# A change to a kernel

A Trainium2 kernel in raw Bass for eight cores. Each change is traced through the code before it is run; then its result is given, and at the end why.

## The inputs

From the reference program:

~~~python
D_MODEL = 2048
BATCH = 1
SEQ = 16384
DEPTH = 1
MIX_WIDTH = D_MODEL
CONV_WIDTH = D_MODEL // 2
ATTN_WIDTH = MIX_WIDTH - CONV_WIDTH
HEAD_DIM = 64
N_HEADS = ATTN_WIDTH // HEAD_DIM
N_KV_HEADS = 2
GQA_GROUP = N_HEADS // N_KV_HEADS
KV_WIDTH = N_KV_HEADS * HEAD_DIM
CONV_KERNEL = 31
WINDOW = 128
BLOCK = 128
ROPE_THETA = 500000.0
ROTARY_DIM = HEAD_DIM // 4
RMS_EPS = 1e-6
LN_EPS = 1e-5
NEG_INF = -1e30
SPLIT_SIZES = (ATTN_WIDTH, KV_WIDTH, KV_WIDTH, ATTN_WIDTH,
               CONV_WIDTH, CONV_WIDTH, CONV_WIDTH)
IN_COLS = sum(SPLIT_SIZES)
SPLIT_POINTS = tuple(int(v) for v in np.cumsum(SPLIT_SIZES)[:-1])
kernel_name = "hymba_conformer_swa_sink_hybrid"
def setup_inputs(seed: int = 0) -> dict:
    key = jax.random.key(seed)
    ks = jax.random.split(key, 16)
    f32 = jnp.float32
    x = jax.random.normal(ks[0], (BATCH, SEQ, D_MODEL), f32)
    positions = jnp.broadcast_to(jnp.arange(SEQ, dtype=jnp.int32), (BATCH, SEQ))
    pre_norm_g = 1.0 + 0.05 * jax.random.normal(ks[1], (DEPTH, D_MODEL), f32)
    w_in = jax.random.normal(ks[2], (DEPTH, D_MODEL, IN_COLS), f32) * D_MODEL ** -0.5
    b_in = 0.02 * jax.random.normal(ks[3], (DEPTH, IN_COLS), f32)
    sinks = jax.random.normal(ks[4], (DEPTH, N_HEADS), f32)
    w_dw = jax.random.normal(ks[5], (DEPTH, CONV_KERNEL, CONV_WIDTH), f32) * CONV_KERNEL ** -0.5
    b_dw = 0.02 * jax.random.normal(ks[6], (DEPTH, CONV_WIDTH), f32)
    conv_ln_g = 1.0 + 0.05 * jax.random.normal(ks[7], (DEPTH, CONV_WIDTH), f32)
    conv_ln_b = 0.02 * jax.random.normal(ks[8], (DEPTH, CONV_WIDTH), f32)
    w_pw = jax.random.normal(ks[9], (DEPTH, CONV_WIDTH, CONV_WIDTH), f32) * CONV_WIDTH ** -0.5
    b_pw = 0.02 * jax.random.normal(ks[10], (DEPTH, CONV_WIDTH), f32)
    w_out = jax.random.normal(ks[11], (DEPTH, MIX_WIDTH, D_MODEL), f32) * MIX_WIDTH ** -0.5
    b_out = 0.02 * jax.random.normal(ks[12], (DEPTH, D_MODEL), f32)
    post_norm_g = 1.0 + 0.05 * jax.random.normal(ks[13], (DEPTH, D_MODEL), f32)
    return {"x": x, "positions": positions, "pre_norm_g": pre_norm_g, "w_in": w_in, "b_in": b_in,
            "sinks": sinks, "w_dw": w_dw, "b_dw": b_dw, "conv_ln_g": conv_ln_g, "conv_ln_b": conv_ln_b,
            "w_pw": w_pw, "b_pw": b_pw, "w_out": w_out, "b_out": b_out, "post_norm_g": post_norm_g}
~~~

## The kernel

This version passes the check below. Parts that the changes do not touch are left out, as marked.

~~~python
import contextlib
import numpy as np
import concourse.bass as bass
import concourse.mybir as mybir
from concourse.bass_utils import run_bass_kernel_spmd
F32 = mybir.dt.float32
BF16 = mybir.dt.bfloat16
I32 = mybir.dt.int32
U8 = mybir.dt.uint8
U16 = mybir.dt.uint16
ALU = mybir.AluOpType
AF = mybir.ActivationFunctionType
D = 2048
# ... lines 14 to 17 left out
SUP = 1024
# ... lines 19 to 64 left out
def out_steps(s):
    first = [("Y", 0, 0), ("Y", 1, 0), ("Y", 0, 1), ("Y", 1, 1), ("Y", 0, 2), ("Y", 0, 3), ("FIN", 0), ("Y", 1, 2),
             ("Y", 1, 3), ("FIN", 1)]
    if s == 1:
        rest = []
        for j in range(2, 7):
            rest += [("Y", j, n) for n in range(4)] + [("FIN", j)]
        return first + rest + [("LAST", 7)]
# ... lines 73 to 81 stand in the diff
        if st[0] != "Y":
            continue
        if k == 3:
            out.append(("NORM", 1))
        if k in P1_AT:
            t = P1_AT[k]
            if t < 8:
                out.append(("NORM", t + 1))
            if t == 8:
                out.append(("BQ",))
        k += 1
    return out + [("KVW",)]
def build_program():
    nc = bass.Bass("TRN2", target_bir_lowering=False)
    x_ext = nc.dram_tensor("x_ext", [TPC + HALO, D], F32, kind="ExternalInput").ap()
    pos_t = nc.dram_tensor("pos_t", [128, NTIL], I32, kind="ExternalInput").ap()
    w_in = nc.dram_tensor("w_in", [128, 16 * INC], F32, kind="ExternalInput").ap()
    w_out = nc.dram_tensor("w_out", [128, 16 * D], F32, kind="ExternalInput").ap()
    w_pw = nc.dram_tensor("w_pw", [128, 8 * 1024], F32, kind="ExternalInput").ap()
    cpack_d = nc.dram_tensor("cpack", [128, NCP], F32, kind="ExternalInput").ap()
    gpre_d = nc.dram_tensor("gpre_bc", [128, D], F32, kind="ExternalInput").ap()
    gpost_d = nc.dram_tensor("gpost_bc", [128, D], F32, kind="ExternalInput").ap()
    bout_d = nc.dram_tensor("bout_bc", [128, D], F32, kind="ExternalInput").ap()
    bqkv_d = nc.dram_tensor("bqkv_bc", [128, 1280], F32, kind="ExternalInput").ap()
    out_d = nc.dram_tensor("out", [TPC, D], F32, kind="ExternalOutput").ap()
    scr = nc.dram_tensor("scr", [2, 128, HW], BF16, kind="Internal").ap()
    def wv(src, col0, ncols, k0=0, nk=16, kt=16):
        return src[:, col0 * kt + k0 * ncols:col0 * kt + (k0 + nk) * ncols].rearrange("p (k n) -> p k n", n=ncols)
    with contextlib.ExitStack() as stack:
        O_XT = 9216
        O_MIX = O_XT + 36864
        O_WB = O_MIX + 32768
        O_Y = O_WB + 32768
        O_Z = O_Y + 32768
        O_KV = O_Z + 16384
        O_CV = O_KV + 7168
        O_AT = O_CV + 17920
        ARENA = O_AT + 26624
# ... lines 120 to 123 left out
        def mk(off, shape, dt):
            n = int(np.prod(shape))
            nb = n * _esz(dt)
            assert off % 4 == 0 and off + nb <= ARENA, (off, nb)
            ap = arena[:, off:off + nb].bitcast(dt)
            if len(shape) == 2:
                ap = ap.rearrange("p (a b) -> p a b", b=shape[1])
            elif len(shape) == 3:
                ap = ap.rearrange("p (a b c) -> p a b c", b=shape[1], c=shape[2])
            elif len(shape) == 4:
                ap = ap.rearrange("p (a b c d) -> p a b c d", b=shape[1], c=shape[2], d=shape[3])
            return ap
# ... lines 136 to 145 left out
        bp = Bump(0, O_XT)
# ... lines 147 to 167 left out
        XT = [mk(O_XT, [16, 1152], BF16), mk(O_XT, [16, 1024], BF16)]
        MIX = mk(O_MIX, [16, SUP], BF16)
        mixc = [mk(O_MIX + k * 2048, [SUP], BF16) for k in range(16)]
        WQ0 = mk(O_WB, [2, 16, 256], BF16)
        WBUF = [mk(O_WB + i * 16384, [16, 512], BF16) for i in range(2)]
        WHALF = [[mk(O_WB + i * 16384 + h * 8192, [8, 512], BF16) for h in range(2)] for i in range(2)]
        WO = [mk(O_Y + i * 16384, [16, 512], BF16) for i in range(2)]
        KVW = mk(O_Z, [16, 256], BF16)
        kT = mk(O_KV, [2, 1152], BF16)
        V = mk(O_KV + 4608, [9, 2, 64], BF16)
        yT = [[mk(O_Y + c * 4096 + h * 2048, [512], F32) for h in range(2)] for c in range(8)]
# ... lines 179 to 186 left out
        rr_us = [mk(O_CV + o_, [NTIL, 8], F32) for o_ in (2048, 5120)]
# ... lines 188 to 191 left out
        at = Bump(O_CV, O_AT)
        qf = [at([512], F32) for _ in range(2)]
        kvf = [at([256], F32) for _ in range(3)]
        kb2 = [at([2, 2, 64], BF16) for _ in range(3)]
        at0, at1 = Bump(at.p, O_AT), Bump(at.p, O_AT)
        qb = [[a([512], BF16) for _ in range(n)] for a, n in ((at0, 4), (at1, 2))]
        rt1 = [[a([8, 2, 8], F32) for _ in range(2)] for a in (at0, at1)]
        rt2 = [[a([8, 2, 8], F32) for _ in range(2)] for a in (at0, at1)]
        rk1 = [[a([2, 2, 8], F32) for _ in range(2)] for a in (at0, at1)]
        rk2 = [[a([2, 2, 8], F32) for _ in range(2)] for a in (at0, at1)]
        bq = [mk(O_Z + 8192, [1024], F32), mk(O_XT + 32768, [1024], F32)]
# ... lines 203 to 209 stand in the diff
        junk = mk(O_AT + 12288, [D], BF16)
        eb = [mk(O_AT + i * 4096, [8, 128], F32) for i in range(2)]
        pn = [mk(O_AT + 8192 + i * 2048, [8, 128], BF16) for i in range(2)]
        ptb = mk(O_AT + 12288, [8, 128], BF16)
        ptc = [mk(O_AT + o_, [8, 128], BF16) for o_ in (14336, 22528, 24576)]
        ub = [mk(O_AT + 16384 + i * 1408, [352], F32) for i in range(2)]
        vb = [mk(O_AT + 19200 + i * 1408, [352], F32) for i in range(2)]
        ysum = [mk(O_MIX + 24576 + i * 2048, [512], F32) for i in range(2)]
# ... lines 218 to 221 left out
        lnb = Bump(O_AT, ARENA)
# ... lines 223 to 225 left out
        yf = [mk(O_Z, [D], F32), mk(O_Z + 8192, [D], F32), mk(O_AT + 16384, [D], F32)]
        gpost = mk(O_KV + 8192, [D], F32)
        bout = mk(O_KV + 16384, [D], F32)
        xr7 = mk(O_AT, [D], F32)
        zq = [mk(O_XT + i * 2048, [512], F32) for i in range(4)]
        junk_l = mk(O_XT + 8192, [512], F32)
        def sem(name):
            return stack.enter_context(nc.semaphore(name))
        l_gpre, l_pos, l_cpa, l_cpb, l_bkv, l_bq = [sem("l_" + n) for n in ("gpre", "pos", "cpa", "cpb", "bkv", "bq")]
        l_x = [sem("l_x%d" % i) for i in range(5)]
        l_kvw = [sem("l_kvw%d" % i) for i in range(2)]
        l_wq = [sem("l_wq%d" % i) for i in range(4)]
        l_wb = [sem("l_wb%d" % i) for i in range(2)]
        l_wh = [[sem("l_wh%d%d" % (i, h)) for h in range(2)] for i in range(2)]
        l_pw = [sem("l_pw%d" % i) for i in range(2)]
        l_w3 = [sem("l_w3%d" % i) for i in range(2)]
        l_wo = [sem("l_wo%d" % i) for i in range(2)]
        l_gpost, l_bout, l_xr = sem("l_gpost"), sem("l_bout"), sem("l_xr")
        l_q = [sem("l_q%d" % i) for i in range(4)]
        l_pt = [sem("l_pt%d" % i) for i in range(2)]
        l_scr = [sem("l_scr%d" % i) for i in range(2)]
        l_rs, l_cp, l_xt = sem("l_rs"), sem("l_cp"), sem("l_xt")
        l_out = [sem("l_out%d" % i) for i in range(3)]
        l_outq = [sem("l_outq%d" % i) for i in range(4)]
        m_gb, m_xt, m_kv, m_kt, m_q, m_qt = [sem("m_" + n) for n in ("gb", "xt", "kv", "kt", "q", "qt")]
        m_ga, m_val, m_gate, m_cv, m_s, m_o = [sem("m_" + n) for n in ("ga", "val", "gate", "cv", "s", "o")]
        m_gc, m_st, m_pw, m_y = [sem("m_" + n) for n in ("gc", "st", "pw", "y")]
        a_ss, a_rms, a_xt, a_sin, a_kp, a_kt, a_qt = [sem("a_" + n) for n in ("ss", "rms", "xt", "sin", "kp", "kt", "qt")]
        a_ga, a_val, a_tanh, a_ex, a_sink, a_cv, a_sq = [sem("a_" + n) for n in ("ga", "val", "tanh", "ex", "sink", "cv", "sq")]
        a_gc, a_mean, a_sd, a_z, a_ys, a_yr = [sem("a_" + n) for n in ("gc", "mean", "sd", "z", "ys", "yr")]
        v_one, v_id, v_tab, v_gb, v_rcp, v_xn, v_xt = [sem("v_" + n) for n in ("one", "id", "tab", "gb", "rcp", "xn", "xt")]
        v_kf, v_km, v_kr, v_kd, v_v, v_qf, v_qm, v_qb = [sem("v_" + n) for n in ("kf", "km", "kr", "kd", "v", "qf", "qm", "qb")]
        v_const, v_h, v_flag, v_dg = [sem("v_" + n) for n in ("const", "h", "flag", "dg")]
        v_sel, v_add, v_max, v_nm, v_si, v_den, v_rden, v_pm, v_o = [
            sem("v_" + n) for n in ("sel", "add", "max", "nm", "si", "den", "rden", "pm", "o")]
        v_msq, v_var, v_rstd, v_ld, v_lm, v_mix = [sem("v_" + n) for n in ("msq", "var", "rstd", "ld", "lm", "mix")]
        v_y, v_yrc, v_yz, v_zg, v_zo = [sem("v_" + n) for n in ("y", "yrc", "yz", "zg", "zo")]
        g_qm, g_qb, g_pn, g_tail, g_ys, g_qs, g_kvt = [sem("g_" + n) for n in ("qm", "qb", "pn", "tail", "ys", "qs", "kvt")]
# ... lines 264 to 269 left out
        def x_place(i):
            s, n = (0, i) if i < 9 else (1, i - 9)
            slot = n % len(xs[s])
            return s, slot, 16 * (n // len(xs[s]) + 1 + (0 if s == 0 else (2, 2, 2)[slot]))
        bank_of = {}
        def pe_program(e):
# ... lines 276 to 282 left out
            def next_bank(stage, i, by, value):
                b = rot["list"][rot["i"] % len(rot["list"])]
                rot["i"] += 1
                wait_bank(b, stage, i, by, value)
                return b
# ... lines 288 to 293 left out
            def kv_tile(s, j, i, b):
                c0 = xcol(s, j)
                for k in range(16):
# ... lines 297 to 303 left out
                    mm = e.matmul(out=bank[b][:, 0:256], lhsT=XT[s][:, k, c0:c0 + 128], rhs=KVW[:, k, :],
                                  start=(k == 0), stop=(k == 15))
                mm.then_inc(m_kv, 1)
            def k_turn(n, slot, b):
                e.wait_ge(v_kd, n + 1)
                for g in range(2):
                    mm = e.transpose(out=bank_bf[b][:, g * 128:(g + 1) * 128],
                                     in_=kb2[slot][:, g, :, :].rearrange("p a d -> p (a d)"), identity=ident)
                mm.then_inc(m_kt, 1)
            def q_tile(s, g, j, b):
                c0 = xcol(s, j)
                if s == 0:
                    e.wait_ge(a_xt, j)
                    e.wait_ge(v_xt, j)
                else:
                    e.wait_ge(l_xt, 16 * j)
                for k in range(16):
                    if g == 0:
                        mm = e.matmul(out=bank[b].rearrange("p (h n) -> p h n", h=2), lhsT=XT[s][:, k, c0:c0 + 128],
                                      rhs=WQ0[:, :, k, :], start=(k == 0), stop=(k == 15))
                    else:
                        mm = e.matmul(out=bank[b], lhsT=XT[s][:, k, c0:c0 + 128], rhs=WBUF[1][:, k, :],
                                      start=(k == 0), stop=(k == 15))
                mm.then_inc(m_q, 1)
            def q_turn(n):
                b = next_bank("qt", n, a_qt, n + 1)
                e.wait_ge(v_qb, 8 + n + 1)
                for t in range(4):
                    mm = e.transpose(out=bank_bf[b][:, t * 128:(t + 1) * 128],
                                     in_=qb[1][n % 2][:, t * 128:(t + 1) * 128], identity=ident)
                mm.then_inc(m_qt, 1)
            def first_half_qkv():
# ... lines 336 to 343 left out
                def step(name, n):
                    if name == "B":
# ... lines 346 to 348 left out
                        e.wait_ge(v_xn, n + 1)
                        wait_bank(bs[0], "xa", n, a_xt, n + 1)
                        wait_bank(bs[1], "xb", n, v_xt, n + 1)
                        xt_tile(xns[0][n % 2], bs, n)
                    elif name in ("Ea", "Eb"):
                        free.append(at_b["B", n][name == "Eb"])
# ... lines 355 to 358 left out
                    elif name == "K1":
                        free.append(at_b["KV", n])
                    elif name == "KT":
                        b = at_b["KT", n] = free.pop(0)
                        wait_bank(b, "kt", n, a_kt, n + 1)
                        k_turn(n, n % 3, b)
                    elif name == "KE":
                        free.append(at_b["KT", n])
                    elif name in ("QA", "QB"):
                        h = int(name == "QB")
                        if h == 0:
                            at_b["Q", n] = free.pop(0)
                            wait_bank(at_b["Q", n], "q", n, v_qf, n + 1)
                        b = at_b["Q", n]
                        c0 = xcol(0, ORDER[n])
                        for k in range(16):
# ... lines 375 to 380 left out
                            mm = e.matmul(out=bank[b][:, h * 256:(h + 1) * 256], lhsT=XT[0][:, k, c0:c0 + 128],
                                          rhs=WQ0[:, h, k, :], start=(k == 0), stop=(k == 15))
                        if h == 1:
                            mm.then_inc(m_q, 1)
                    elif name == "QF":
                        free.append(at_b["Q", n])
# ... lines 387 to 389 left out
                e.wait_ge(l_wb[1], 16)
                for j in range(1, 9):
                    q_tile(0, 1, j, next_bank("q", 7 + j, v_qf, 8 + j))
                    if j < 3:
                        for name, n in step_b[j - 1]:
                            step(name, n)
            def second_half_qkv():
                rot["list"] = list(range(8))
                e.wait_ge(l_wq[0], 32)
                e.wait_ge(l_wq[1], 32)
                for j in range(1, 9):
# ... lines 401 to 419 stand in the diff
                        e.wait_ge(l_wb[c // 4], (16, 32)[c // 4] + s * (32, 80)[c // 4])
                    for t2 in range(2):
                        b = next_bank("ga", 16 * s + 2 * c + t2, a_ga, 16 * s + 2 * c + t2 + 1)
                        c0 = xcol(s, 1) + t2 * 512
                        for k in range(16):
                            mm = e.matmul(out=bank[b], lhsT=WBUF[c // 4][:, k, (c % 4) * 128:(c % 4 + 1) * 128],
# ... lines 426 to 432 stand in the diff
                wbuf, o = WBUF[(c // 2) % 2], (c % 2) * 256
                bv = next_bank("val", i, a_val, i + 1)
                for k in range(16):
                    if gi == 0 and c % 2 == 0:
                        if c < 4 and k == 0:
                            e.wait_ge(l_wb[c // 2], (32, 48)[c // 2] + s * (32, 80)[c // 2])
                        if c >= 4 and k % 8 == 0:
                            e.wait_ge(l_wh[c // 2 % 2][k // 8], 16 + s * (32, 16)[c // 2 % 2])
                    mm = e.matmul(out=bank[bv][:, 0:n], lhsT=wbuf[:, k, o:o + 128], rhs=XT[s][:, k, st:st + n],
                                  start=(k == 0), stop=(k == 15))
                mm.then_inc(m_val, 1)
                bg = next_bank("gate", i, a_tanh, i + 1)
                for k in range(16):
                    mm = e.matmul(out=bank[bg][:, 0:n], lhsT=wbuf[:, k, o + 128:o + 256], rhs=XT[s][:, k, st:st + n],
                                  start=(k == 0), stop=(k == 15))
                mm.then_inc(m_gate, 1)
            def conv_taps(s, c, t2):
                by = next_bank("cv", 16 * s + 2 * c + t2, a_cv, 16 * s + 2 * c + t2 + 1)
                if t2 == 0:
                    e.wait_ge(v_dg, 8 * s + c + 1)
                    e.wait_ge(l_rs, 64 * (8 * s + c + 1))
# ... lines 454 to 459 left out
            def scores(s, u):
                g, j = units[u]
                if u == 0:
                    e.wait_ge(a_kt, (9, 17)[s])
# ... lines 464 to 467 left out
                for t in range(4):
                    for eh in range(2):
# ... lines 470 to 472 left out
                        mm = e.matmul(out=bank[b][:, (t % 2) * 256:(t % 2) * 256 + 256],
                                      lhsT=MIX[64 * eh:64 * eh + 64, 4 * g + t, (j - 1) * 128:j * 128],
# ... lines 475 to 477 left out
            def values(s, u):
# ... lines 479 to 482 left out
                for kb in range(2):
                    kt = j - 1 + kb
                    e.wait_ge(v_pm, 2 * (16 * s + u) + kb + 1)
                    for eh in range(2):
                        for dq in range(2):
                            q4 = eh * 2 + dq
                            mm = e.matmul(out=bank[OB][32 * q4:32 * q4 + 32, :], lhsT=V[:, kt, g, 32 * dq:32 * dq + 32],
# ... lines 490 to 497 left out
            def conv_gates(s, c):
                for t2 in range(2):
                    b = next_bank("gc", 16 * s + 2 * c + t2, a_gc, 16 * s + 2 * c + t2 + 1)
                    c0 = xcol(s, 1) + t2 * 512
                    for k in range(16):
                        if t2 == 0 and c == 0 and k % 8 == 0:
                            e.wait_ge(l_wh[0][k // 8], 32 + 32 * s)
                        if t2 == 0 and c == 4 and k == 0:
                            e.wait_ge(l_wb[1], 64 + 80 * s)
                        mm = e.matmul(out=bank[b], lhsT=WBUF[c // 4][:, k, (c % 4) * 128:(c % 4 + 1) * 128],
                                      rhs=XT[s][:, k, c0:c0 + 512], start=(k == 0), stop=(k == 15))
# ... lines 509 to 546 left out
            def pointwise(s):
                for c2 in range(8):
                    if c2 % 4 == 0:
                        e.wait_ge(l_pw[c2 // 4], 16 * (s + 1))
                    for t2 in range(2):
                        b = next_bank("pw", 16 * s + 2 * c2 + t2, v_mix, 16 * s + 2 * c2 + t2 + 1)
# ... lines 553 to 558 left out
            def out_projection(s):
                at_y = 0
                met = set()
                for st in out_steps(s):
                    if st[0] in ("Y", "LAST"):
                        for n in ([st[2]] if st[0] == "Y" else range(4)):
# ... lines 565 to 572 left out
                            b = next_bank("y", 32 * s + at_y - 1, v_y, 32 * s + at_y)
                            for k in range(16):
                                if n < 2 and n not in met:
                                    e.wait_ge(l_wo[n], 16 * (s + 1))
                                if n == 2 and n not in met:
                                    e.wait_ge(l_wb[1], 80 + 80 * s)
# ... lines 579 to 583 left out
                                mm = e.matmul(out=bank[b], lhsT=MIX[:, k, j * 128:(j + 1) * 128], rhs=rhs[:, k, :],
# ... lines 585 to 592 left out
                glu_attention(s)
                layer_norm(s)
                pointwise(s)
                out_projection(s)
        def act_program(e):
            def sum_squares(i):
                s, slot, landed = x_place(i)
                sm = smp[(i if s == 0 else i - 9) % 4]
# ... lines 601 to 612 stand in the diff
                c0 = xcol(s, j)
                e.wait_ge(m_xt, 2 * i + 1)
                e.copy(out=XT[s][:, 0:8, c0:c0 + 128],
                       in_=bank_bf[bank_of["xa", i]].rearrange("p (k n) -> p k n", n=128)).then_inc(a_xt, 1)
            def k_pass(i, slot):
                e.wait_ge(v_kf, i + 1)
                e.copy(out=kb2[slot][:, :, 0, 16:64],
                       in_=kvf[slot][:, 0:128].rearrange("p (h d) -> p h d", d=64)[:, :, 16:64]).then_inc(a_kp, 1)
            def k_copy(i, j):
                e.wait_ge(m_kt, i + 1)
                e.copy(out=kT[:, :, j * 128:(j + 1) * 128],
                       in_=bank_bf[bank_of["kt", i]][:, 0:256].rearrange("p (g n) -> p g n", n=128)).then_inc(a_kt, 1)
            def q_copy(n):
                g, j = units[n]
                e.wait_ge(m_qt, n + 1)
                e.copy(out=MIX[:, 4 * g:4 * g + 4, (j - 1) * 128:j * 128],
                       in_=bank_bf[bank_of["qt", n]][:, 0:512].rearrange("p (t n) -> p t n", n=128)).then_inc(a_qt, 1)
            def first_half_qkv():
                def step(name, n):
# ... lines 632 to 641 left out
                        k_pass(n, n % 3)
                    elif name == "KE":
                        k_copy(n, ORDER[n])
                e.wait_ge(v_one, 1)
                e.activation(out=smp[3][:, 0:1], in_=onesr[:, 0:1], func=AF.Sqrt)
                for name, n in step_a:
                    step(name, n)
                for part in step_b:
# ... lines 650 to 669 stand in the diff
                        if s == 0:
                            e.wait_ge(v_qf, 16)
                        else:
                            e.wait_ge(l_out[1], 16 * 3)
                    for t2 in range(2):
                        i = 16 * s + 2 * c + t2
                        e.wait_ge(m_ga, i + 1)
# ... lines 677 to 683 stand in the diff
                    e.wait_ge(v_nm, w + 1)
                    if w >= 2:
                        e.wait_ge(g_pn, w - 1)
                for h in range(4 * part, 4 * part + 4):
                    e.activation(out=eu[:, h, :], in_=SV[:, h, 0, :], func=AF.Exp, scale=0.125, bias=st["nm"][:, h:h + 1],
                                 accum_out=st["rsum"][:, h:h + 1]).then_inc(a_ex, 1)
                if part == 1:
                    e.wait_ge(v_si, w + 1)
# ... lines 692 to 712 left out
            def conv_out(s, c, t2):
# ... lines 714 to 720 left out
                e.activation(out=qsum[t2] if c == 0 else sq[t2], in_=yT[c][t2], func=AF.Square).then_inc(a_sq, 1)
# ... lines 722 to 759 left out
            def out_projection(s):
                at_y = fins = 0
                for st in out_steps(s):
                    if st[0] == "Y":
                        at_y += 1
                    elif st[0] == "FIN":
# ... lines 766 to 768 left out
                        sm = smb[2 + j % 2]
                        e.wait_ge(v_y, 32 * s + at_y)
                        e.activation(out=MIX[:, :, j * 128:(j + 1) * 128],
                                     in_=yf[Y_OF[s][j]].rearrange("p (k n) -> p k n", n=128), func=AF.Square,
                                     accum_out=sm[:, 0:1]).then_inc(a_ys, 1)
                        e.wait_ge(a_ys, i + 1)
                        e.activation(out=sm[:, 1:2], in_=sm[:, 0:1], func=AF.Sqrt, scale=1.0 / D, bias=RMS_EPS).then_inc(a_yr, 1)
                    elif st[0] == "NORM":
                        sum_squares(8 + st[1])
                    elif st[0] == "LAST":
                        sm = smb[2 + st[1] % 2]
                        for n in range(4):
# ... lines 781 to 783 left out
                            e.activation(out=junk_l, in_=yf[1][:, n * 512:(n + 1) * 512], func=AF.Square,
                                         accum_out=sml[:, n:n + 1]).then_inc(a_ys, 1)
                        e.wait_ge(v_zo, 1)
                        e.activation(out=sm[:, 1:2], in_=sm[:, 0:1], func=AF.Sqrt, scale=1.0 / D, bias=RMS_EPS).then_inc(a_yr, 1)
# ... lines 788 to 792 left out
                attention_gates(s)
                glu_attention(s)
                layer_norm(s)
                out_projection(s)
        def dve_program(e):
            def x_norm(i):
                s, slot, _ = x_place(i)
                n = i if s == 0 else i - 9
                rsb = smp[n % 4][:, 1:2]
# ... lines 802 to 809 stand in the diff
                c0 = xcol(s, j)
                e.tensor_copy(out=XT[s][:, 8:16, c0:c0 + 128],
                              in_=bank_bf[bank_of["xb", i]].rearrange("p (k n) -> p k n", n=128)
                              )._wait_ge(m_xt, 2 * i + 2).then_inc(v_xt, 1)
            def angles(j, H):
                return [cs[:, j, o:o + 8].unsqueeze(1).unsqueeze(1).broadcast_to([128, H, 2, 8]) for o in (0, 8)]
            def k_bias(s, i, slot):
                if i >= 3:
                    e.wait_ge(a_kp, i - 2)
                    e.wait_ge(m_kt, i - 2)
                e.tensor_tensor(out=kvf[slot], in0=bank[bank_of["kv", i]][:, 0:256], in1=bkv[s],
                                op=ALU.add)._wait_ge(m_kv, i + 1).then_inc(v_kf, 1)
            def k_rope(s, i, j, slot, p):
                cos, sin = angles(8 * s + j, 2)
                u = kvf[slot][:, 0:128].rearrange("p (h d) -> p h d", d=64)[:, :, 0:16].rearrange("p h (t e) -> p h t e", e=8)
                a1, a2, dst = rk1[s][p], rk2[s][p], kb2[slot][:, :, 0, :]
# ... lines 826 to 830 left out
            def k_twice(i, j, slot):
                e.wait_ge(a_kp, i + 1)
                e.tensor_copy(out=kb2[slot][:, :, 1, :], in_=kb2[slot][:, :, 0, :])._wait_ge(v_kr, 2 * i + 2).then_inc(v_kd, 1)
                e.tensor_copy(out=V[:, j, :, :], in_=kvf[slot][:, 128:256].rearrange("p (h d) -> p h d", d=64)).then_inc(v_v, 1)
            def q_bias(s, m):
                g = m // 8 % 2
                if 2 <= m < 10:
                    e.wait_ge(g_qb, m - 1)
                e.tensor_tensor(out=qf[m % 2], in0=bank[bank_of["q", m]], in1=bq[s][:, g * 512:(g + 1) * 512],
                                op=ALU.add)._wait_ge(m_q, m + 1).then_inc(v_qf, 1)
            def q_rope(s, m, j):
                cos, sin = angles(8 * s + j, 8)
                src = qf[m % 2].rearrange("p (h d) -> p h d", d=64)
                slot = m % len(qb[s])
                dst = qb[s][slot].rearrange("p (h d) -> p h d", d=64)
                u = src[:, :, 0:16].rearrange("p h (t e) -> p h t e", e=8)
                a1, a2 = rt1[s][m % 2], rt2[s][m % 2]
                e.tensor_tensor(out=a1, in0=u, in1=cos, op=ALU.mult)._wait_ge(v_qf, m + 1).then_inc(v_qm, 1)
                e.tensor_tensor(out=a2, in0=u, in1=sin, op=ALU.mult).then_inc(v_qm, 1)
                if s == 0:
                    e.wait_ge(l_q[j % 4], 16 * (m // 4))
                elif m >= 18:
                    e.wait_ge(m_qt, m - 17)
                e.tensor_tensor(out=dst[:, :, 0:8], in0=a1[:, :, 0, :], in1=a2[:, :, 1, :],
                                op=ALU.subtract)._wait_ge(v_qm, 2 * (m - 8) + 2)
                e.tensor_tensor(out=dst[:, :, 8:16], in0=a1[:, :, 1, :], in1=a2[:, :, 0, :], op=ALU.add)
                e.tensor_copy(out=dst[:, :, 16:64], in_=src[:, :, 16:64]).then_inc(v_qb, 1)
# ... lines 858 to 877 left out
            def first_half_qkv():
                def step(name, n):
# ... lines 880 to 893 left out
                    elif name == "QF":
                        if n == 0:
                            e.wait_ge(l_bq, 16)
                        q_bias(0, n)
# ... lines 898 to 908 left out
                                op0=ALU.mult).then_inc(v_const, 1)
                e.tensor_scalar(out=nsink, in0=cp(C_SINK, C_SINK + 16), scalar1=-1.0, scalar2=None,
                                op0=ALU.mult).then_inc(v_const, 1)
                for j in range(1, 9):
                    q_bias(0, 7 + j)
                    q_rope(0, 7 + j, j)
                    if j < 3:
                        for name, n in step_b[j - 1]:
                            step(name, n)
# ... lines 918 to 926 stand in the diff
                for j in range(1, 9):
# ... lines 928 to 936 stand in the diff
                e.copy_predicated(out=SV[:, :, 0, :], mask=msel, data=SV[:, :, 1, :])._wait_ge(m_s, w + 1).then_inc(v_sel, 1)
                if s == 0 and j == 1:
                    e.tensor_tensor(out=SV[:, :, 0, :], in0=SV[:, :, 0, :],
                                    in1=cp(C_MADD, C_MADD + 128).unsqueeze(1).broadcast_to([128, 8, 128]),
                                    op=ALU.add)._wait_ge(v_sel, w + 1).then_inc(v_add, 1)
                    e.wait_ge(v_add, g + 1)
                e.tensor_reduce(out=st["nmx"], in_=SV[:, :, 0, :], axis=mybir.AxisListType.X, op=ALU.max,
                                negate=True)._wait_ge(v_sel, w + 1).then_inc(v_max, 1)
# ... lines 945 to 958 left out
            def gate_values(s, u):
# ... lines 960 to 963 left out
                e.tensor_tensor(out=MIX[:, 4 * g:4 * g + 4, (j - 1) * 128:j * 128],
# ... lines 965 to 1046 left out
            def y_bias(s, i, j, n):
# ... lines 1048 to 1051 left out
                if s == 0 and b == 2:
                    e.wait_ge(v_xn, 17)
                e.tensor_tensor(out=yf[b][:, n * 512:(n + 1) * 512], in0=bank[bank_of["y", i]],
                                in1=bout[:, n * 512:(n + 1) * 512], op=ALU.add)._wait_ge(m_y, i + 1).then_inc(v_y, 1)
            def out_projection(s):
                at_y = fins = 0
                e.wait_ge(l_bout, 16 * (s + 1))
                for st in out_steps(s):
                    if st[0] == "Y":
# ... lines 1061 to 1076 left out
                    elif st[0] == "LAST":
                        j = st[1]
                        sm = smb[2 + j % 2]
# ... lines 1080 to 1084 left out
                        e.tensor_reduce(out=sm[:, 0:1], in_=sml[:, 0:4], axis=mybir.AxisListType.X,
                                        op=ALU.add)._wait_ge(a_ys, 15 + 4).then_inc(v_zo, 1)
                        e.reciprocal(out=sm[:, 1:2], in_=sm[:, 1:2])._wait_ge(a_yr, 16).then_inc(v_yrc, 1)
                        e.wait_ge(l_xr, 16)
                        e.wait_ge(v_yrc, 16)
                        for n in range(4):
                            e.scalar_tensor_tensor(out=zq[n], in0=zq[n], scalar=sm[:, 1:2], in1=xr7[:, n * 512:(n + 1) * 512],
# ... lines 1092 to 1101 left out
        def pool_program(e):
            def q_rope(m, j):
                cos, sin = [cs[:, j, o:o + 8].unsqueeze(1).unsqueeze(1).broadcast_to([128, 8, 2, 8]) for o in (0, 8)]
                src = qf[m % 2].rearrange("p (h d) -> p h d", d=64)
                dst = qb[0][m % 4].rearrange("p (h d) -> p h d", d=64)
                u = src[:, :, 0:16].rearrange("p h (t e) -> p h t e", e=8)
                a1, a2 = rt1[0][m % 2], rt2[0][m % 2]
                e.tensor_tensor(out=a1, in0=u, in1=cos, op=ALU.mult)._wait_ge(v_qf, m + 1).then_inc(g_qm, 1)
                e.tensor_tensor(out=a2, in0=u, in1=sin, op=ALU.mult).then_inc(g_qm, 1)
                if m >= 4:
                    e.wait_ge(l_q[j % 4], 16 * (m // 4))
                e.tensor_tensor(out=dst[:, :, 0:8], in0=a1[:, :, 0, :], in1=a2[:, :, 1, :],
                                op=ALU.subtract)._wait_ge(g_qm, 2 * m + 2)
                e.tensor_tensor(out=dst[:, :, 8:16], in0=a1[:, :, 1, :], in1=a2[:, :, 0, :], op=ALU.add)
                e.tensor_copy(out=dst[:, :, 16:64], in_=src[:, :, 16:64]).then_inc(g_qb, 1)
            def load(to, src, col0, done, ncols=512, k0=0, nk=16, kt=16):
                e.dma_start(out=to, in_=wv(src, col0, ncols, k0, nk, kt)).then_inc(done, 16)
            def first_half_qkv():
# ... lines 1120 to 1124 left out
                for name, n in step_a:
                    if name == "QR":
                        if n == 0:
                            e.wait_ge(a_sin, 2)
                        q_rope(n, ORDER[n])
                        if n == 3:
                            load(WBUF[1], w_in, 512, l_wb[1])
                e.wait_ge(m_q, 8)
            def attention_gates(s):
                if s == 1:
                    e.wait_ge(m_q, 24)
                load(WBUF[0], w_in, 1280, l_wb[0])
                e.wait_ge(m_q, 16 + 16 * s)
                load(WBUF[1], w_in, 1792, l_wb[1])
                e.wait_ge(m_ga, 16 * s + 8)
                load(WBUF[0], w_in, 2304, l_wb[0])
                e.wait_ge(m_ga, 16 * s + 16)
                load(WBUF[1], w_in, 2304 + 512, l_wb[1])
# ... lines 1143 to 1159 left out
            def glu_attention(s):
# ... lines 1161 to 1178 left out
                e.wait_ge(l_rs, 64 * 8 * (s + 1))
                load(WBUF[1], w_in, 4864, l_wb[1])
                conv_sums(s, 7, 0)
                conv_sums(s, 7, 1)
                if s == 0:
                    e.tensor_copy(out=kvt[:, 0:2, :], in_=kT[:, :, 1024:1152])._wait_ge(a_kt, 9).then_inc(g_kvt, 1)
                    e.tensor_copy(out=kvt[:, 2, :].rearrange("p (g d) -> p g d", d=64), in_=V[:, 8, :, :]
                                  )._wait_ge(v_v, 9).then_inc(g_kvt, 1)
            def output_weights(s):
# ... lines 1188 to 1194 left out
                load(WBUF[1], w_out, 1024, l_wb[1])
# ... lines 1196 to 1198 left out
            def out_projection(s):
                at_y = fins = 0
                for st in out_steps(s):
                    if st[0] == "Y":
                        at_y += 1
                    elif st[0] == "FIN":
                        j = st[1]
                        i = 8 * s + fins
                        fins += 1
                        r_out = s * SUP + j * 128
                        if fins == 1:
                            e.wait_ge(l_cp, 16 * (8, 15)[s])
                        e.wait_ge(v_yz, i + 1)
                        e.dma_start(out=out_d[r_out:r_out + 128, :], in_=yf[Y_OF[s][j]],
                                    accum_op=ALU.add).then_inc(l_out[Y_OF[s][j]], 16)
                    elif st[0] == "WQ0":
                        e.wait_ge(m_y, 32 * s + at_y)
                        e.wait_ge(l_xt, 128)
                        for h in range(2):
                            load(mk(O_WB + h * 8192, [16, 256], BF16), w_in, 256 * h, l_wq[h], 256)
                    elif st[0] == "WQ1":
                        e.wait_ge(m_y, 32 * s + at_y)
                        load(WBUF[1], w_in, 512, l_wb[1])
                    elif st[0] == "KVW":
                        e.wait_ge(l_out[0], 16 * STORES[0])
                        load(KVW, w_in, 1024, l_kvw[0], 256)
            for s in range(NSUP):
                if s == 0:
                    first_half_qkv()
# ... lines 1228 to 1231 left out
        def sp_program(e):
            def x_load(i, j):
                s, slot, _ = x_place(i)
                row = s * SUP + j * 128
                e.dma_start(out=xs[s][slot], in_=x_ext[row:row + 128, :]).then_inc(l_x[slot], 16)
            def q_turn(m, j, ready, value):
                e.wait_ge(ready, value)
                g = m // 8 % 2
                e.dma_start(out=MIX[:, 4 * g:4 * g + 4, (j - 1) * 128:j * 128], in_=qb[0][m % 4],
                            transpose=True).then_inc(l_q[j % 4], 16)
            def first_half_qkv():
                e.dma_start(out=grow[0:1, :], in_=gpre_d[0:1, :]).then_inc(l_gpre, 16)
                x_load(0, ORDER[0])
                e.dma_start(out=pos_i, in_=pos_t).then_inc(l_pos, 16)
                e.dma_start(out=cpa, in_=cpack_d[:, 0:NCA]).then_inc(l_cpa, 16)
                x_load(1, ORDER[1])
                x_load(2, ORDER[2])
                e.dma_start(out=bkv[0], in_=bqkv_d[:, 1024:1280]).then_inc(l_bkv, 16)
                x_load(3, ORDER[3])
                e.wait_ge(l_wq[2], 16)
                x_load(4, ORDER[4])
                e.dma_start(out=bq[0], in_=bqkv_d[:, 0:1024]).then_inc(l_bq, 16)
                for name, n in step_a:
                    if name == "N":
                        if n + 5 < 9:
                            e.wait_ge(v_xn, n + 1)
                            x_load(n + 5, ORDER[n + 5])
                        if n == 3:
                            e.dma_start(out=cpb, in_=cpack_d[:, NCA:NCP]).then_inc(l_cpb, 16)
                    elif name == "QT":
                        q_turn(n, ORDER[n], g_qb, n + 1)
                for j in range(1, 9):
                    q_turn(7 + j, j, v_qb, j)
# ... lines 1265 to 1273 left out
            def glu_attention(s):
                for c in range(8):
# ... lines 1276 to 1282 left out
                    if w >= 2:
                        e.wait_ge(l_rs, 64 * (w - 1))
# ... lines 1285 to 1288 left out
                    for i in range(4):
                        e.dma_start(out=rs[32 * i:32 * (i + 1), :, 0:HW - i],
                                    in_=scr[c % 2].rearrange("(g p) n -> p g n", p=32)[:, :, i:HW]).then_inc(l_rs, 16)
                    weights_turn(s, 2 * c + 1)
                    if c < (NJ if s + 1 < NSUP else NJ - 1):
                        r0 = s * SUP + c * 128
                        e.dma_start(out=out_d[r0:r0 + 128, :], in_=x_ext[r0 + HALO:r0 + HALO + 128, :]).then_inc(l_cp, 16)
            def out_projection(s):
# ... lines 1297 to 1300 left out
                if s == 0:
                    e.wait_ge(l_wb[1], 80)
                    e.dma_start(out=gp, in_=gpre_d).then_inc(l_gpre, 16)
                    e.wait_ge(a_z, 16)
                    e.wait_ge(g_kvt, 2)
                    for t in range(1, 4):
                        x_load(8 + t, t)
                else:
                    e.wait_ge(a_z, 32)
                    r_in = s * SUP + HALO + 7 * 128
                    e.dma_start(out=xr7, in_=x_ext[r_in:r_in + 128, :]).then_inc(l_xr, 16)
                for st in out_steps(s):
# ... lines 1313 to 1321 stand in the diff
                    elif st[0] == "LAST":
                        j = st[1]
                        r_out = s * SUP + j * 128
                        for n in range(4):
                            e.wait_ge(v_zo, n + 2)
                            e.dma_start(out=out_d[r_out:r_out + 128, n * 512:(n + 1) * 512], in_=zq[n]).then_inc(l_outq[n], 16)
            for s in range(NSUP):
                if s == 0:
                    first_half_qkv()
                else:
                    second_half_qkv()
# ... lines 1333 to 1346 left out
def _host_inputs(x, positions, pre_norm_g, w_in, b_in, sinks, w_dw, b_dw, conv_ln_g, conv_ln_b,
                 w_pw, b_pw, w_out, b_out, post_norm_g):
    f32 = np.float32
    x2 = np.asarray(x, f32).reshape(SEQ, D)
# ... lines 1351 to 1359 left out
    def chunks(w, sizes):
        kt = w.shape[0] // 128
        parts, c0 = [], 0
        for n in sizes:
            parts.append(w[:, c0:c0 + n].reshape(kt, 128, n).transpose(1, 0, 2).reshape(128, kt * n))
# ... lines 1365 to 1371 left out
    gpre = bc(np.asarray(pre_norm_g)[0], D)
    gpost = bc(np.asarray(post_norm_g)[0], D)
    boutb = bc(np.asarray(b_out)[0], D)
# ... lines 1375 to 1401 left out
    for c in range(NCORES):
        t0 = c * TPC
        xe = np.zeros((TPC + HALO, D), f32)
# ... lines 1405 to 1415 left out
        in_maps.append({
# ... lines 1417 to 1421 left out
def kernel(**inputs):
# ... lines 1423 to 1428 left out
    return out.reshape(1, SEQ, D)
~~~

## The check

Each version is built for the chip and then run in the instruction-level simulator with its race detector on. The run must end, and the outputs must be finite and agree with the reference within bounds. A version can fail by a data race, a semaphore race, a deadlock, NaN or inf, wrong values, a read of memory that it has not written, or a refusal by the build. The simulator fills memory that was never written with NaN and refuses most reads of bytes that still belong to an earlier tile. The race detector takes semaphore waits and drains, with what follows from them, as order. Queue order serves between TensorE's matmuls and transposes, except in the row-tile case below; on another engine it does not order a compute instruction's write after an earlier compute instruction's read, whatever the distance. It also counts as data races, when nothing orders them, two engines on one PSUM bank and 32-partition quadrant, reads included; two matmuls from different row tiles of one tiling mode into one bank and quadrant; and two Pool instructions in which different Q7 cores both read or both write the same 16 partitions, the cores being counted from each operand's start partition. A wait on an engine's compute instruction covers its earlier compute instructions. Most reads of SBUF or PSUM bytes last written under another tensor's name are refused, padding included.

## Change 1, to the kernel above

~~~diff
--- before.py
+++ after.py
@@ -73,9 +73,11 @@
     rest = []
     for j in range(2, 5):
         rest += [("Y", j, n) for n in range(4)] + [("FIN", j)]
-    rest += [("Y", 5, 3), ("Y", 5, 2), ("Y", 6, 3), ("Y", 7, 3), ("WQ0",), ("Y", 6, 2), ("Y", 7, 2), ("WQ1",)]
+    rest += [("Y", 5, 3), ("Y", 5, 2), ("Y", 6, 3), ("Y", 7, 3), ("WQ0",), ("Y", 6, 2), ("Y", 7, 2)]
     for j in (5, 6, 7):
         rest += [("Y", j, 0), ("Y", j, 1), ("FIN", j)]
+        if j == 6:
+            rest.append(("WQ1",))
     out, k = [], 0
     for st in first + rest:
         out.append(st)
@@ -203,7 +205,9 @@
         bkv = [mk(O_Z + 12288, [256], F32), at1([256], F32)]
         xs = [[mk(O_Y + i * 8192, [D], F32) for i in range(3)] + [mk(O_MIX + 16384 + i * 8192, [D], F32) for i in range(2)],
               [mk(O_AT + 8192, [D], F32), mk(O_KV, [D], F32), mk(O_AT, [D], F32)]]
-        xns = [[mk(O_Y + 24576 + i * 4096, [D], BF16) for i in range(2)], [mk(O_XT + 32768, [D], BF16)]]
+        xns = [[mk(O_Y + 24576 + i * 4096, [D], BF16) for i in range(2)],
+               [mk(o_, [D], BF16) for o_ in (O_AT + 8192, O_KV, O_AT)]]
+        junk1 = mk(O_XT + 32768, [D], BF16)
         gp = mk(O_AT + 16384, [D], F32)
         grow = mk(O_AT, [D], F32)
         onesr = mk(O_AT + 8192, [128], F32)
@@ -401,19 +405,16 @@
                     q_tile(1, 0, j, next_bank("q", 15 + j, v_qf, 16 + j))
                     if j > 1:
                         q_turn(j - 2)
+                e.wait_ge(l_wb[1], 96)
+                for j in range(1, 9):
+                    q_tile(1, 1, j, next_bank("q", 23 + j, v_qf, 24 + j))
+                    q_turn(6 + j)
                 for j in range(1, 9):
                     kv_tile(1, j, 8 + j, next_bank("kv", 8 + j, v_kf, 9 + j))
                     if j == 1:
-                        q_turn(7)
+                        q_turn(15)
                     else:
                         k_turn(7 + j, (j - 2) % 3, next_bank("kt", 7 + j, a_kt, 8 + j))
-                e.wait_ge(l_wb[1], 96)
-                for j in range(1, 9):
-                    q_tile(1, 1, j, next_bank("q", 23 + j, v_qf, 24 + j))
-                    if j == 1:
-                        k_turn(16, 7 % 3, next_bank("kt", 16, a_kt, 17))
-                    else:
-                        q_turn(8 + j - 2)
             def attention_gates(s):
                 for c in range(8):
                     if c % 4 == 0:
@@ -426,7 +427,7 @@
                                           rhs=XT[s][:, k, c0:c0 + 512], start=(k == 0), stop=(k == 15))
                         mm.then_inc(m_ga, 1)
                         if s == 1 and c == 0 and t2 == 0:
-                            q_turn(15)
+                            k_turn(16, 7 % 3, next_bank("kt", 16, a_kt, 17))
             def glu_group(s, c, gi):
                 st, h0, n = GRP[s][gi]
                 i = 24 * s + 3 * c + gi
@@ -601,12 +602,8 @@
                 e.wait_ge(l_x[slot], landed)
                 if i == 9:
                     e.wait_ge(m_gc, 16)
-                if i <= 9:
-                    e.activation(out=junk if s == 0 else xns[1][0], in_=xs[s][slot], func=AF.Square,
-                                 accum_out=sm[:, 0:1]).then_inc(a_ss, 1)
-                else:
-                    e.activation(out=MIX[:, :, 0:128], in_=xs[s][slot].rearrange("p (k n) -> p k n", n=128), func=AF.Square,
-                                 accum_out=sm[:, 0:1]).then_inc(a_ss, 1)
+                e.activation(out=junk if s == 0 else junk1, in_=xs[s][slot], func=AF.Square,
+                             accum_out=sm[:, 0:1]).then_inc(a_ss, 1)
                 e.wait_ge(a_ss, i + 1)
                 e.activation(out=sm[:, 1:2], in_=sm[:, 0:1], func=AF.Sqrt, scale=1.0 / D, bias=RMS_EPS).then_inc(a_rms, 1)
             def xt_copy(s, j, i):
@@ -650,20 +647,17 @@
                     for name, n in part:
                         step(name, n)
             def second_half_qkv():
-                for n in range(7):
+                for n in range(15):
                     q_copy(n)
                 e.wait_ge(g_kvt, 2)
-                e.wait_ge(v_xn, 17)
+                e.wait_ge(l_xt, 128)
                 e.copy(out=kT[:, :, 0:128], in_=kvt[:, 0:2, :])
                 for j in range(1, 9):
                     k_pass(8 + j, (j - 1) % 3)
                     if j == 1:
-                        q_copy(7)
+                        q_copy(15)
                     else:
                         k_copy(7 + j, j - 1)
-                k_copy(16, 8)
-                for n in range(8, 15):
-                    q_copy(n)
             def attention_gates(s):
                 for c in range(8):
                     if c == 4:
@@ -677,7 +671,7 @@
                         e.activation(out=GA[:, c, t2 * 512:(t2 + 1) * 512], in_=bank[bank_of["ga", i]], func=AF.Silu,
                                      bias=cp(C_BGA + c, C_BGA + c + 1)).then_inc(a_ga, 1)
                         if s == 1 and c == 0 and t2 == 0:
-                            q_copy(15)
+                            k_copy(16, 8)
             def exps(s, u, part):
                 w, st, eu = 16 * s + u, ast[u % 3], eb[u % 2]
                 if part == 0:
@@ -802,8 +796,6 @@
                 e.reciprocal(out=rsb, in_=rsb)._wait_ge(a_rms, i + 1).then_inc(v_rcp, 1)
                 if s == 0 and i >= 2:
                     e.wait_ge(m_xt, 2 * (i - 1))
-                if i > 9:
-                    e.wait_ge(l_xt, 16 * (i - 9))
                 e.scalar_tensor_tensor(out=xns[s][n % len(xns[s])], in0=xs[s][slot], scalar=rsb, in1=gp, op0=ALU.mult,
                                        op1=ALU.mult)._wait_ge(v_rcp, i + 1).then_inc(v_xn, 1)
             def xt_copy(s, j, i):
@@ -918,9 +910,11 @@
             def second_half_qkv():
                 e.wait_ge(l_bq, 32)
                 e.wait_ge(v_yz, 8)
-                for j in range(1, 9):
-                    q_bias(1, 15 + j)
-                    q_rope(1, 15 + j, j)
+                e.wait_ge(l_xt, 128)
+                for g in range(2):
+                    for j in range(1, 9):
+                        q_bias(1, 15 + 8 * g + j)
+                        q_rope(1, 15 + 8 * g + j, j)
                 e.tensor_copy(out=V[:, 0, :, :], in_=kvt[:, 2, :].rearrange("p (g d) -> p g d", d=64)
                               )._wait_ge(g_kvt, 2).then_inc(v_v, 1)
                 e.wait_ge(l_bkv, 32)
@@ -928,9 +922,6 @@
                     k_bias(1, 8 + j, (j - 1) % 3)
                     k_rope(1, 8 + j, j, (j - 1) % 3, (j - 1) % 2)
                     k_twice(8 + j, j, (j - 1) % 3)
-                for j in range(1, 9):
-                    q_bias(1, 23 + j)
-                    q_rope(1, 23 + j, j)
             def select_max(s, u):
                 g, j = units[u]
                 w, st = 16 * s + u, ast[u % 3]
@@ -1313,9 +1304,10 @@
                     if st[0] == "NORM":
                         t = st[1]
                         e.wait_ge(v_xn, 8 + t + 1)
-                        e.dma_start(out=XT[1][:, :, (t - 1) * 128:t * 128], in_=xns[1][0], transpose=True).then_inc(l_xt, 16)
-                        if t < 6:
-                            x_load(8 + t + 3, t + 3)
+                        e.dma_start(out=XT[1][:, :, (t - 1) * 128:t * 128], in_=xns[1][(t - 1) % 3], transpose=True).then_inc(l_xt, 16)
+                        if 2 <= t < 7:
+                            e.wait_ge(l_xt, 16 * (t - 1))
+                            x_load(8 + t + 2, t + 2)
                     elif st[0] == "BQ":
                         e.wait_ge(l_xt, 128)
                         e.dma_start(out=bq[1], in_=bqkv_d[:, 0:1024]).then_inc(l_bq, 16)
~~~

### Trace

1. The hunks in order.
   - `out_steps`: "WQ1" moves from after ("Y",7,2) to after ("FIN",6).
   - `xns[1]` becomes three tiles at O_AT+8192, O_KV and O_AT, the offsets of `xs[1]`; `junk1` takes O_XT+32768.
   - PE second half: both q passes now precede the kv pass, with q_turn(15) at kv j=1.
   - PE gates: k_turn(16) replaces q_turn(15).
   - `sum_squares`: junk output goes to `junk1` for s=1, no longer to MIX.
   - ACT second half: q_copy 0..14, a wait on `l_xt` 128 instead of `v_xn` 17, then k work with q_copy(15); k_copy(16,8) moves into the gates.
   - DVE `x_norm` loses `l_xt >= 16*(i-9)`; DVE second half gains `l_xt` 128 and runs both q groups first.
   - SP: the transpose reads `xns[1][(t-1) % 3]`; the reload now follows `e.wait_ge(l_xt, 16 * (t - 1))`.

2. WQ1. The load overwrites WBUF[1], read by the n=2 output steps. ("Y",7,2) still precedes it, and Pool waits `m_y` at a later count than before. PE needs `l_wb[1]` 96 only in the second q pass. Ahead of WQ1 Pool blocks on nothing that needs it, so this hunk closes.

3. Does the in-place norm damage its source? Input element n is at byte 4n, the bf16 output at byte 2n, so a write never overtakes an unread source. `scalar_tensor_tensor` has two tensor inputs. The Trainium skill (VectorE: DVE Perf Modes) confines the mode that splits one tensor over both ports to single-source ops, so one ascending pass holds. ACT's read of xs is complete because the reciprocal waits `a_rms` i+1. All views come from one arena, so the name stays the same.

4. `junk1`. It spans O_XT+32768 to +36864, while XT[1] ends at +32768. The first write, i=9, follows `m_gc` 16, after the XT[0] readers there. Each later write follows ACT's own wait on `a_ss`. The load of bq[1] into these bytes waits `l_xt` 128. The eighth transpose follows `v_xn` 17, which follows `a_rms` 17, so the bytes are free by then.

5. O_KV reuse. xns[1][1] covers O_KV..+4096, and ACT's kT copy writes there. It now waits `l_xt` 128, all eight transposes. DVE's V and qf[0] writes touch the old fp32 tile (O_KV+4608 onward, and O_CV..+1024); `l_xt` 128 covers x_norm through `v_xn`. At 128 every increment issued to that semaphore is needed, so that count is sound.

6. The q and k reorder.
   - PE's first loop does q_turn 0..6, the second does q_turn(6+j) = 7..14, then q_turn(15). ACT copies 0..14, then 15 after k_pass(9), which needs `v_kf` 10 from kv tile 9, already issued.
   - DVE m=24 waits `m_qt` 7, met by q_turn(6). q_turn(15) waits `v_qb` 24, met at m=31.
   - Is qf overwritten under a reader? q_bias(24) waits `m_q` 25. That tile is issued after q_turn(6), which waits `v_qb` 15, hence m=22 is done. For m=25, q_turn(7) gives `v_qb` 16, so m=23 is done. Both are ordered.
   - k_turn(9..15) run at kv j=2..8. k_turn(16) waits `v_kd` 17 after the first gate tile, and ACT runs k_copy(16,8) after the first gate copy. k_pass(12) reuses slot 0 after k_copy(10) waited `m_kt` 11. Scores wait `a_kt` 17, which on ACT is now later than q_copy(15).
   - Pool loads WBUF[0] after `m_q` 24 and WBUF[1] after `m_q` 32, each after its q readers. KVW at O_Z is overwritten by none of the printed loads in this span. No cycle appears.

7. The SP reload, run by hand.
   - Before the loop, x_load of i=9, 10, 11 fills slots 0, 1, 2.
   - NORM 1: `v_xn` 10, transpose of slot 0, `l_xt` += 16.
   - NORM 2: `v_xn` 11, transpose of slot 1, `l_xt` += 16, then wait `l_xt` 16, then x_load(12,4) into slot 0.
   - NORM 4: transpose of slot 0 again, wait 48, x_load(14,6) into slot 2.
   - NORM 6: wait 80, x_load(16,8). NORM 7 and 8 load nothing.
   The intended meaning of the wait at t is that transpose t-1 and all before it have landed.

8. Is that meaning guaranteed? At t=2, transposes 1 and 2 have both been issued to the same semaphore when the wait for 16 begins. Something would have to make transpose 1 finish before transpose 2 is issued. Transpose 2 waits only `v_xn` 11. x_norm(10) waits `a_rms`, fed by slot 1's own load. The removed DVE wait, `l_xt >= 16*(i-9)`, was the line that held x_norm(10) until transpose 1 had landed and so kept one transpose in flight. None of the printed waits replaces it. PE's Y steps run in between and take time, but time is no order.

9. What does one queue give? The Trainium skill (DMA: Bandwidth & Descriptors) says completion is not FIFO per issuing engine. It also says that two DMAs in flight on one semaphore can fill a lower count between them, and advises one semaphore per in-flight slot. The wait for 16 can therefore be met partly by transpose 2. The load of slot 0 would then overwrite xns[1][0] while transpose 1 still reads it. The same holds at t=3 (32, with transpose 3 in flight) through t=6 (80, with transpose 6 in flight).

10. Is sharing like this normal elsewhere in the kernel? `l_x`, `l_q`, `l_out` and `l_outq` are split per slot. The `l_cp` wait of 128 is a full total of the copies issued by then. PE's `l_xt` 16*j waits in q_tile come after `l_wq` 32, whose Pool load waited `l_xt` 128, so those are closed. The SP wait is the only partial count printed with a second increment outstanding.

11. Weighing. The reorder, the in-place tiles and the bank releases hold together. The SP wait is ambiguous between two outstanding increments on the printed lines, and this concerns the semaphore before it concerns the bytes. The overwritten slot is the consequence and would count as a data race if the detector named it so. The doubt is whether the detector treats two transposes from one queue as ordered increments. The forecast is a semaphore race on `l_xt` at the t=2 wait.

Verdict before the run: it fails with a semaphore race (chance of passing: 22 in 100).

### Result

The version failed with a semaphore race.

~~~text
SemaphoreRace: SP (I-10508) waits for semaphore $142 l_xt >= 16, which can be met by SP (I-10505) (incremented it to 16) and also by SP (I-10507) (incremented it to 32): on hardware the wait may pass after either.
~~~

## Trying a fix

Steps 8 and 9 found this fault. I-10508 is the SP wait for `l_xt` 16 at t=2; I-10505 and I-10507 are transposes 1 and 2, raising it to 16 and 32. Waiting before every later transpose orders all eight increments, also for the partial waits in `q_tile`.

~~~diff
--- before.py
+++ after.py
@@ -1305,7 +1305,8 @@
                         t = st[1]
                         e.wait_ge(v_xn, 8 + t + 1)
+                        if t > 1:
+                            e.wait_ge(l_xt, 16 * (t - 1))
                         e.dma_start(out=XT[1][:, :, (t - 1) * 128:t * 128], in_=xns[1][(t - 1) % 3], transpose=True).then_inc(l_xt, 16)
                         if 2 <= t < 7:
-                            e.wait_ge(l_xt, 16 * (t - 1))
                             x_load(8 + t + 2, t + 2)
                     elif st[0] == "BQ":
~~~

Each wait now asks for the full total issued, and transpose t follows it, so its increment cannot fill that count. The reload still follows the landing of transpose t-1 in its slot. DVE keeps its freedom to normalise ahead. PE's `l_xt` waits of 16 to 128 meet a fully ordered chain. No cycle arises, since an issued transpose needs nothing further. The remaining risk is a fault hidden in the q and k reorder or in left-out bank lines. Chance of passing: 84 in 100.

The patched version passed the check.

The pass confirms that waiting before each transpose from the second on removes the race; nothing was run on a chip. The patch cures the fault and keeps the three in-place tiles and DVE's freedom from the wait. It gives up having two transposes in flight, which the failing version allowed. The single run does not show whether the waits at t=7 and t=8, placed for PE's lower counts, are needed by the detector.

## Why change 1 failed

The rule is in the message and in the Trainium skill's page "DMA: Bandwidth & Descriptors": two DMAs in flight on one semaphore can fill a lower count between them. Before the change, x_norm(10) overwrote the one `xns[1][0]`, so DVE first waited for the transpose that read it.

A chip could be harmed: the wait may pass while that transpose still reads, and x_load(12, 4) then overwrites its source. That corruption is not run.

The trace in hindsight. Steps 8 and 9 decided it, and the result settles the doubt in step 11: two transposes from one queue are not taken as ordered.

Step 10 calls PE's `l_xt` waits of 16*j "closed" because they follow the full total. That makes the bytes safe. For the semaphore, an increment that a wait does not count must come after the wait or after the increments it counts, unless the waiting engine already knows that it has landed. In the failing version nothing ordered transpose 7's increment after transpose 6's, but PE knew both through `l_wq` 32 before its wait for 96. The waits of the patched version put all eight increments in order.

The step's "only partial count printed" is not established: `e.wait_ge(l_rs, 64 * (w - 1))` is a partial count whose surrounding lines are left out. The kernel before the change passed with it, so it is not shown to be a fault.

Neither run reports a fault in the orders argued in steps 3 to 6, and the patched version passed with them in place.

To carry over. When a change removes a wait that held back the next DMA on a shared semaphore, recount every partial wait on that semaphore with the extra DMA in flight. A count below the issued total then proves no particular transfer has landed, unless each later increment is ordered after the ones counted or after the wait.
